# Stage A mixer: gate projection and mix-norm statistics moved inside the q/k/u projection loop, with the spatial-gating steps re-spaced

A Trainium2 kernel in raw Bass for eight cores, reviewed for correctness before it was run.

## The reference

~~~python
import jax, jax.numpy as jnp
from jax import lax
import numpy as np
D_MODEL = 2048
BATCH = 4
SEQ = 8192
DEPTH = 1
DEC_BATCH = 1
DEC_SEQ = 16384
PAST_LEN = 128
GRID_W = 64
NA_KH = 8
NA_KW = 16
H_A = 16
DH_A = 64
D_A = H_A * DH_A
H_B = 16
DH_B = 64
D_B = H_B * DH_B
CHUNK = 128
D_MIX = D_A + D_B
D_IN_MIX = 3 * D_A + 2 * D_B
D_FF = 5632
EPS = 1e-6
kernel_name = "hymba_natten_gmlp_macaron_encoder"
def rmsnorm(x, g):
    x32 = x.astype(jnp.float32)
    y = x32 * lax.rsqrt(jnp.mean(x32 * x32, axis=-1, keepdims=True) + EPS)
    return (y * g.astype(jnp.float32)).astype(x.dtype)
def swiglu(h, w_in, w_out):
    gate, up = jnp.split(h @ w_in, 2, axis=-1)
    return (jax.nn.silu(gate) * up) @ w_out
def neighbourhood_attention(q, k, v, rpb):
    b, t, h, dh = q.shape
    rows = t // GRID_W
    kh = min(NA_KH, rows)
    qg = q.reshape(b, rows, GRID_W, h, dh)
    kg = k.reshape(b, rows, GRID_W, h, dh)
    vg = v.reshape(b, rows, GRID_W, h, dh)
    r = jnp.arange(rows)
    row_start = jnp.clip(r - kh // 2, 0, rows - kh)
    key_rows = row_start[:, None] + jnp.arange(kh)[None, :]
    k_blk = jnp.take(kg, key_rows, axis=1)
    v_blk = jnp.take(vg, key_rows, axis=1)
    c = jnp.arange(GRID_W)
    col_start = jnp.clip(c - NA_KW // 2, 0, GRID_W - NA_KW)
    col_off = c[None, :] - c[:, None]
    col_valid = (c[None, :] >= col_start[:, None]) & (c[None, :] < col_start[:, None] + NA_KW)
    row_off = key_rows - r[:, None]
    ri = (row_off + NA_KH - 1)[:, None, :, None]
    ci = (jnp.clip(col_off, -(NA_KW - 1), NA_KW - 1) + NA_KW - 1)[None, :, None, :]
    bias = rpb[:, ri, ci].astype(jnp.float32)
    bias = jnp.where(col_valid[None, :, None, :], bias, -jnp.inf)
    scale = dh ** -0.5
    s = jnp.einsum('brqhd,brkwhd->bhrqkw', qg, k_blk).astype(jnp.float32) * scale + bias
    p = jax.nn.softmax(s.reshape(b, h, rows, GRID_W, kh * GRID_W), axis=-1)
    p = p.reshape(b, h, rows, GRID_W, kh, GRID_W).astype(v.dtype)
    o = jnp.einsum('bhrqkw,brkwhd->brqhd', p, v_blk)
    return o.reshape(b, t, h * dh)
def spatial_gating(u, g, gate_norm, w_s, b_s):
    b, t, _ = u.shape
    g = rmsnorm(g, gate_norm)
    gc = g.reshape(b, t // CHUNK, CHUNK, H_B, DH_B)
    mixed = jnp.einsum('hpq,bcqhd->bcphd', w_s, gc) + b_s.T[None, None, :, :, None]
    return u * mixed.reshape(b, t, D_B)
def encoder_layer(x, ffn1_norm, ffn1_w_in, ffn1_w_out, mix_norm, w_in_mix, q_norm, k_norm,
                  attn_rpb, gate_norm, w_spatial, b_spatial, out_norm_a, out_norm_b, w_out_mix,
                  ffn2_norm, ffn2_w_in, ffn2_w_out, final_norm):
    b, t, _ = x.shape
    x = x + 0.5 * swiglu(rmsnorm(x, ffn1_norm), ffn1_w_in, ffn1_w_out)
    h = rmsnorm(x, mix_norm)
    z = h @ w_in_mix
    q, k, v, u, g = jnp.split(z, [D_A, 2 * D_A, 3 * D_A, 3 * D_A + D_B], axis=-1)
    q = rmsnorm(q.reshape(b, t, H_A, DH_A), q_norm)
    k = rmsnorm(k.reshape(b, t, H_A, DH_A), k_norm)
    v = v.reshape(b, t, H_A, DH_A)
    a = neighbourhood_attention(q, k, v, attn_rpb)
    sg = spatial_gating(jax.nn.gelu(u, approximate=False), jax.nn.gelu(g, approximate=False),
                        gate_norm, w_spatial, b_spatial)
    o = jnp.concatenate([rmsnorm(a, out_norm_a), rmsnorm(sg, out_norm_b)], axis=-1) @ w_out_mix
    x = x + o
    x = x + 0.5 * swiglu(rmsnorm(x, ffn2_norm), ffn2_w_in, ffn2_w_out)
    return rmsnorm(x, final_norm)
def setup_inputs(seed: int = 0) -> dict:
    key = jax.random.key(seed)
    ks = jax.random.split(key, 22)
    f32 = jnp.float32
    def nrm(k, shape, scale):
        return jax.random.normal(k, shape, f32) * scale
    def gain(k, shape):
        return 1.0 + 0.05 * jax.random.normal(k, shape, f32)
    return {
        "x_prompt": nrm(ks[0], (BATCH, SEQ, D_MODEL), 1.0),
        "x_sample": nrm(ks[1], (DEC_BATCH, DEC_SEQ, D_MODEL), 1.0),
        "ffn1_norm": gain(ks[2], (DEPTH, D_MODEL)),
        "ffn1_w_in": nrm(ks[3], (DEPTH, D_MODEL, 2 * D_FF), D_MODEL ** -0.5),
        "ffn1_w_out": nrm(ks[4], (DEPTH, D_FF, D_MODEL), D_FF ** -0.5),
        "mix_norm": gain(ks[5], (DEPTH, D_MODEL)),
        "w_in_mix": nrm(ks[6], (DEPTH, D_MODEL, D_IN_MIX), D_MODEL ** -0.5),
        "q_norm": gain(ks[7], (DEPTH, DH_A)),
        "k_norm": gain(ks[8], (DEPTH, DH_A)),
        "attn_rpb": nrm(ks[9], (DEPTH, H_A, 2 * NA_KH - 1, 2 * NA_KW - 1), 0.1),
        "gate_norm": gain(ks[10], (DEPTH, D_B)),
        "w_spatial": nrm(ks[11], (DEPTH, H_B, CHUNK, CHUNK), CHUNK ** -0.5),
        "b_spatial": gain(ks[12], (DEPTH, H_B, CHUNK)),
        "out_norm_a": gain(ks[13], (DEPTH, D_A)),
        "out_norm_b": gain(ks[14], (DEPTH, D_B)),
        "w_out_mix": nrm(ks[15], (DEPTH, D_MIX, D_MODEL), D_MIX ** -0.5),
        "ffn2_norm": gain(ks[16], (DEPTH, D_MODEL)),
        "ffn2_w_in": nrm(ks[17], (DEPTH, D_MODEL, 2 * D_FF), D_MODEL ** -0.5),
        "ffn2_w_out": nrm(ks[18], (DEPTH, D_FF, D_MODEL), D_FF ** -0.5),
        "final_norm": gain(ks[19], (DEPTH, D_MODEL)),
    }
def reference(x_prompt, x_sample, ffn1_norm, ffn1_w_in, ffn1_w_out, mix_norm, w_in_mix, q_norm,
              k_norm, attn_rpb, gate_norm, w_spatial, b_spatial, out_norm_a, out_norm_b, w_out_mix,
              ffn2_norm, ffn2_w_in, ffn2_w_out, final_norm):
    def run(x):
        for l in range(DEPTH):
            x = encoder_layer(x, ffn1_norm[l], ffn1_w_in[l], ffn1_w_out[l], mix_norm[l], w_in_mix[l],
                              q_norm[l], k_norm[l], attn_rpb[l], gate_norm[l], w_spatial[l],
                              b_spatial[l], out_norm_a[l], out_norm_b[l], w_out_mix[l],
                              ffn2_norm[l], ffn2_w_in[l], ffn2_w_out[l], final_norm[l])
        return x
    y_prompt = run(x_prompt)
    y_sample = run(x_sample)
    return (y_prompt, y_sample)
~~~

## The kernel before

This version passed the check below.

Parts that the change does not touch are left out, as marked.

~~~python
import numpy as np
import concourse.bass as bass
import concourse.mybir as mybir
from concourse.bass_utils import run_bass_kernel_spmd
F32 = mybir.dt.float32
BF16 = mybir.dt.bfloat16
AF = mybir.ActivationFunctionType
ALU = mybir.AluOpType
D = 2048
C = 16
DFF = 5632
HC = 44
T = 512
HT = 448
NEG = -30000.0
EPS = 1e-6
NCORES = 8
NT_FULL = 12
STRICT_SAME_ENGINE = True
MASK_ENG = "dve"
class Tok:
    __slots__ = ("kind", "sem", "val", "key")
# ... lines 23 to 30 left out
class Sched:
    NDMA = 24
    SEM_MAX = 4000
    def __init__(self, nc):
# ... lines 35 to 44 left out
        self.dma_sems = [nc.alloc_semaphore(f"dq{i}") for i in range(self.NDMA)]
# ... lines 46 to 51 left out
    def _new_sem(self, e):
        self.semgen[e] += 1
        self.sem[e] = self.nc.alloc_semaphore(f"s_{e}_{self.semgen[e]}")
# ... lines 55 to 64 left out
    def _deps(self, e, reads, writes):
        for r in reads:
            if r.w is not None:
                self._dep1(e, r.w)
        for w in writes:
            if w.w is not None:
                self._dep1(e, w.w)
            for t in w.r.values():
                self._dep1(e, t)
    def _dep1(self, e, t):
        if t.kind == e:
            if e == "pe" or not STRICT_SAME_ENGINE:
                return
        self._wait(e, t)
# ... lines 79 to 94 left out
    def dma(self, q, out, in_, reads=(), writes=(), after=None):
        self._deps(q, reads, writes)
        if after is not None:
            self._wait(q, after)
        lo, hi = (0, 8) if q == "sp" else (8, self.NDMA)
# ... lines 100 to 121 left out
    def barrier(self, engines=None):
        toks = self.all_tokens()
        for e in engines or list(self.eng):
            for t in toks:
                if t.kind == e:
# ... lines 127 to 133 left out
def build_program(NT, tops, bots):
    nc = bass.Bass("TRN2", target_bir_lowering=False)
    S = Sched(nc)
    NTOK_EXT = NT * T + 512
    def dram_in(name, shape, dt=F32):
        return nc.dram_tensor(name, list(shape), dt, kind="ExternalInput").ap()
    def dram_scr(name, shape, dt):
        return nc.dram_tensor(name, list(shape), dt, kind="Internal").ap()
# ... lines 142 to 156 left out
    y = nc.dram_tensor("y", [NT, 128, C * T], F32, kind="ExternalOutput").ap()
# ... lines 158 to 169 left out
    def wr(key):
        if key not in wres:
            wres[key] = Res()
        return wres[key]
# ... lines 174 to 179 left out
    def arena(name, nbytes):
        return nc.sbuf_tensor(name, [128, nbytes // 4], F32).__enter__()
# ... lines 182 to 194 left out
    psum = [nc.psum_tensor(f"ps{i}", [128, 512], F32).__enter__()[:, :] for i in range(8)]
    ps_res = [Res(f"ps{i}") for i in range(8)]
    PS_POOLS = {"all": list(range(8)), "m": [0, 1, 7], "s": [2, 3, 4], "o": [5, 6]}
# ... lines 198 to 203 left out
    CONST = arena("const", 18 * 1024)
    XA = arena("xa", 32768)
    HA = arena("ha", 16384)
    HB = arena("hb", 16384)
    HIDA = arena("hida", 45056)
    NG = 11
    WRA = arena("wra", NG * 4096)
    MISC = arena("misc", 37 * 1024)
# ... lines 212 to 234 left out
    X = view(XA, 0, F32, [C, T])
# ... lines 236 to 238 left out
    XR = [[r] for r in X_res]
    HID = view(HIDA, 0, BF16, [HC, T])
    seg = [Res(f"seg{i}") for i in range(6)]
    MIXR = view(HIDA, 0, F32, [T])
    EPT = view(HIDA, 2048, F32, [T])
    ACCS = view(HIDA, 4096, F32, [T])
    QN = view(HIDA, 8192, BF16, [8, T])
    KN = view(HIDA, 16384, BF16, [8, T])
    SG = view(HIDA, 24576, F32, [8, T])
# ... lines 248 to 266 left out
    SQ = [malloc(F32, [T]) for _ in range(2)]
    SQ_res = [Res() for _ in range(2)]
    ACC = malloc(F32, [T])
    ACC_res = Res()
    RSTD = malloc(F32, [T])
    RSTD_res = Res()
    STMP = [malloc(F32, [T]) for _ in range(2)]
    STMP_res = [Res() for _ in range(2)]
    SGN = malloc(BF16, [8, T])
    SGN_res = Res()
    SSQ = malloc(F32, [8])
    SSQ_res = Res()
    RT = malloc(F32, [4])
    RT_res = Res()
    WM = [malloc(F32, [64]) for _ in range(2)]
# ... lines 282 to 284 left out
    GG = valloc_a(F32, [1024])
    GG_res = Res()
    GN = [valloc_a(BF16, [1024]) for _ in range(2)] + [view(HIDA, 40960 + 2048 * k, BF16, [1024]) for k in range(2)]
    GN_res = [Res(), Res(), seg[5], seg[5]]
    VTOK = [valloc_a(BF16, [8, 4, 64]) for _ in range(2)]
# ... lines 290 to 293 left out
    PT = [valloc_b(BF16, [T]) for _ in range(4)]
    PT_res = [Res() for _ in range(4)]
    RSC = valloc_b(F32, [T])
    RSC_res = Res()
    RDEN = valloc_b(F32, [T])
# ... lines 299 to 301 left out
    ACCA = valloc_b(F32, [T])
    ACCA_res = Res()
    halloc = allocator(HB, 16384)
    KP = [halloc(BF16, [2 * T]) for _ in range(2)]
    KP_res = [Res() for _ in range(2)]
    VP = [halloc(BF16, [8, 128]) for _ in range(3)]
    VP_res = [Res() for _ in range(3)]
    QP = [halloc(BF16, [T]) for _ in range(3)]
    QP_res = [Res() for _ in range(3)]
    RSTDA = halloc(F32, [T])
    RSTDA_res = Res()
    AN = ggb2.bitcast(BF16).rearrange("p (a b) -> p a b", a=8, b=T)
    AN_res = [Res() for _ in range(8)]
    TP = [wb2[:, k * 512:(k + 1) * 512].bitcast(BF16) for k in range(4)]
# ... lines 316 to 363 left out
        if conv["k"] < len(deferred):
            dst, src, key = deferred[conv["k"]]
            conv["k"] += 1
            S.dma("pool", dst, src, writes=[wr(key)], after=tok)
    def norm_stat(c, x_ap, xr, acc=None):
        w = x_ap.shape[-1]
        a, ar = acc or (ACC, ACC_res)
        if c == 0:
            S.op("act", lambda e: e.activation(out=a[:, 0:w], in_=x_ap, func=AF.Square), reads=xr, writes=[ar])
        else:
            sq, sr = SQ[c % 2], SQ_res[c % 2]
            S.op("act", lambda e: e.activation(out=sq[:, 0:w], in_=x_ap, func=AF.Square), reads=xr, writes=[sr])
            S.op("dve", lambda e: e.tensor_tensor(out=a[:, 0:w], in0=a[:, 0:w], in1=sq[:, 0:w], op=ALU.add),
                 reads=[sr, ar], writes=[ar])
    def norm_rstd(w, Dn, acc=None, rstd=None, pool="all"):
        ps, pr = ps_get(pool)
        a, ar = acc or (ACC, ACC_res)
        r, rr = rstd or (RSTD, RSTD_res)
        S.op("pe", lambda e: e.matmul(ps[:, 0:w], onesf, a[:, 0:w], start=True, stop=True),
             reads=[ar, const_res], writes=[pr])
        S.op("act", lambda e: e.activation(out=r[:, 0:w], in_=ps[:, 0:w], func=AF.Ln, bias=epsb[:, 0:1],
                                           scale=1.0 / Dn),
             reads=[pr, const_res], writes=[rr])
        S.op("act", lambda e: e.activation(out=r[:, 0:w], in_=r[:, 0:w], func=AF.Exp, scale=-0.5),
             reads=[rr], writes=[rr])
    def norm_apply(c, x_ap, xr, gcol0, out, ores, rstd=None):
        w = x_ap.shape[-1]
        rs, rr = rstd or (RSTD, RSTD_res)
        S.op("dve", lambda e: e.scalar_tensor_tensor(out=out, in0=x_ap, scalar=gv[:, gcol0 + c:gcol0 + c + 1],
                                                     in1=rs[:, 0:w], op0=ALU.mult, op1=ALU.mult),
             reads=xr + [rr, const_res], writes=ores)
    def ffn_in(f, H, H_res, W, pace, rstd=None):
        for j in range(HC):
            slot, sres = ring_load([w1i, w2i][f][j], win_s[f][j], ("win", f, j), 4096)
            sv = slot.rearrange("p (gu kc col) -> p gu kc col", gu=2, kc=16, col=128)
            psg, prg = ps_get()
            psu, pru = ps_get()
            for kc in range(16):
                S.op("pe", lambda e, kc=kc: e.matmul(psg[:, 0:W], sv[:, 0, kc, :], H[:, kc, 0:W],
                                                     start=(kc == 0), stop=(kc == 15)),
                     reads=sres + [H_res[kc]], writes=[prg])
            for kc in range(16):
                S.op("pe", lambda e, kc=kc: e.matmul(psu[:, 0:W], sv[:, 1, kc, :], H[:, kc, 0:W],
                                                     start=(kc == 0), stop=(kc == 15)),
                     reads=sres + [H_res[kc]], writes=[pru])
            st, sr = STMP[j % 2], STMP_res[j % 2]
            if rstd is None:
                S.op("act", lambda e: e.activation(out=st[:, 0:W], in_=psg[:, 0:W], func=AF.Silu), reads=[prg], writes=[sr])
            else:
                if j == 0:
                    rstd()
                S.op("dve", lambda e: e.tensor_tensor(out=st, in0=psg, in1=RSTD, op=ALU.mult),
                     reads=[prg, RSTD_res], writes=[sr])
                S.op("act", lambda e: e.activation(out=st, in_=st, func=AF.Silu), reads=[sr], writes=[sr])
                S.op("dve", lambda e: e.tensor_tensor(out=st, in0=st, in1=RSTD, op=ALU.mult),
                     reads=[sr, RSTD_res], writes=[sr])
            tok = S.op("dve", lambda e: e.tensor_tensor(out=HID[:, j, 0:W], in0=st[:, 0:W], in1=psu[:, 0:W], op=ALU.mult),
                       reads=[sr, pru], writes=[seg[j // 8]])
            if pace and j % 5 == 4:
                conv_step(tok)
    def ffn_out(f, W, side=None, every=7, hnext=None):
        n = 0
        for m in range(16):
            slot, sres = ring_load([w1o, w2o][f][m], wout_s[f][m], ("wout", f, m), 5632)
            sv = slot.rearrange("p (j col) -> p j col", j=44, col=128)
            ps, pr = ps_get("all" if side is None else "m")
            for j in range(HC):
                S.op("pe", lambda e, j=j: e.matmul(ps[:, 0:W], sv[:, j, :], HID[:, j, 0:W], start=(j == 0),
                                                   stop=(j == HC - 1)),
                     reads=sres + [seg[j // 8]], writes=[pr])
                n += 1
                if side is not None and n % every == 0:
                    next(side, None)
            S.op("dve", lambda e: e.scalar_tensor_tensor(out=Xc[m][:, 0:W], in0=ps[:, 0:W], scalar=0.5,
                                                         in1=Xc[m][:, 0:W], op0=ALU.mult, op1=ALU.add),
                 reads=[pr, X_res[m]], writes=[X_res[m]])
            if hnext is not None:
                hn, hr = hnext
                S.op("act", lambda e: e.activation(out=hn[:, m, 0:W], in_=Xc[m][:, 0:W], func=AF.Copy,
                                                   scale=gv[:, 16 + m:17 + m]), reads=[X_res[m], const_res], writes=[hr[m]])
            norm_stat(m, Xc[m][:, 0:W], [X_res[m]])
    def stage_a(i):
        halo = i == NT
        W = HT if halo else T
        H, H_res = Hb[i % 2], Hb_res[i % 2]
        HN, HN_res = Hb[(i + 1) % 2], Hb_res[(i + 1) % 2]
        WN = HT if i + 1 == NT else T
        ffn_in(0, H, H_res, W, 1 <= i < NT)
        ffn_out(0, W, hnext=(H, H_res))
        if not halo:
            for g in range(4):
                S.dma("pool", x1_s[i][:, g * 4 * T:(g + 1) * 4 * T], X[:, 4 * g:4 * g + 4, :].rearrange("p a b -> p (a b)"),
                      reads=X_res[4 * g:4 * g + 4], writes=[x1_res[i][g]])
            load_x(i + 1)
        nxt = [Xc[c][:, 0:WN] for c in range(C)]
        nblk = [min(128, W - b * 128) for b in range(4)]
        def mix_stats():
            ps, pr = ps_get()
            pt, ptr = ps_get()
            S.op("pe", lambda e: e.matmul(ps[:, 0:W], onesf, ACC[:, 0:W], start=True, stop=True),
                 reads=[ACC_res, const_res], writes=[pr])
            for b in range(4):
                M = nblk[b]
                S.op("pe", lambda e, b=b, M=M: e.matmul(pt[0:M, b:b + 1], ACC[:, b * 128:b * 128 + M], onesf[:, 0:1],
                                                        start=True, stop=True), reads=[ACC_res, const_res], writes=[ptr])
            for M, lo, hi in ([(128, 0, 4)] if W == T else [(128, 0, 3), (nblk[3], 3, 4)]):
                S.op("act", lambda e, M=M, lo=lo, hi=hi: e.activation(out=RT[0:M, lo:hi], in_=pt[0:M, lo:hi], func=AF.Ln,
                                                                      bias=epsb[0:M, 0:1], scale=1.0 / D),
                     reads=[ptr, const_res], writes=[RT_res])
                S.op("act", lambda e, M=M, lo=lo, hi=hi: e.activation(out=RT[0:M, lo:hi], in_=RT[0:M, lo:hi], func=AF.Exp,
                                                                      scale=-0.5), reads=[RT_res], writes=[RT_res])
            S.op("act", lambda e: e.activation(out=MIXR[:, 0:W], in_=ps[:, 0:W], func=AF.Ln, bias=epsb[:, 0:1],
                                               scale=1.0 / D), reads=[pr, const_res], writes=[seg[0]])
            S.op("act", lambda e: e.activation(out=MIXR[:, 0:W], in_=MIXR[:, 0:W], func=AF.Exp, scale=-0.5),
                 reads=[seg[0]], writes=[seg[0]])
            S.op("dve", lambda e: e.tensor_scalar(out=EPT[:, 0:W], in0=ps[:, 0:W], scalar1=EPS / D, scalar2=EPS * EPS,
                                                  op0=ALU.mult, op1=ALU.add), reads=[pr], writes=[seg[0]])
        def tm_weights(a):
            svs, srs = [], []
            for t in range(2):
                s, r = ring_load(wtm[a + t], wtm_s[a + t], ("wtm", a + t), 8192)
                svs.append(s.rearrange("p (kc col) -> p kc col", kc=16, col=512))
                srs.append(r)
            return svs, srs
        def tm_proj(blk, svs, srs):
            M = nblk[blk]
            pss = []
            for t in range(2):
                ps, pr = ps_get()
                for kc in range(16):
                    S.op("pe", lambda e, kc=kc: e.matmul(ps[0:M], H[:, kc, blk * 128:blk * 128 + M], svs[t][:, kc, :],
                                                         start=(kc == 0), stop=(kc == 15)),
                         reads=srs[t] + [H_res[kc]], writes=[pr])
                pss.append((ps, pr))
            return pss
        def g_gate(blk, pss):
            gn, gr = GN[blk], GN_res[blk]
            for t in range(2):
                ps, pr = pss[t]
                S.op("act", lambda e: e.activation(out=GG[:, t * 512:(t + 1) * 512], in_=ps, func=AF.Gelu,
                                                   scale=RT[:, blk:blk + 1]), reads=[pr, RT_res], writes=[GG_res])
            S.op("act", lambda e: e.activation(out=gn, in_=GG, func=AF.Square, accum_out=SSQ[:, 0:1]),
                 reads=[GG_res], writes=[gr, SSQ_res])
            S.op("act", lambda e: e.activation(out=SSQ[:, 1:2], in_=SSQ[:, 0:1], func=AF.Sqrt, bias=epsb[:, 0:1],
                                               scale=1.0 / 1024), reads=[SSQ_res, const_res], writes=[SSQ_res])
            S.op("dve", lambda e: e.reciprocal(out=SSQ[:, 2:3], in_=SSQ[:, 1:2]), reads=[SSQ_res], writes=[SSQ_res])
            S.op("dve", lambda e: e.scalar_tensor_tensor(out=gn, in0=GG, scalar=SSQ[:, 2:3], in1=ggb,
                                                         op0=ALU.mult, op1=ALU.mult),
                 reads=[GG_res, SSQ_res, const_res], writes=[gr])
        def g_spatial(blk):
            gn, gr = GN[blk], GN_res[blk]
            for c4 in range(2):
                ps, pr = ps_get()
                for cc in range(4):
                    c = c4 * 4 + cc
                    for o in range(2):
                        S.op("pe", lambda e, c=c, cc=cc, o=o: e.matmul(
                            ps[64 * o:64 * o + 64, cc * 128:(cc + 1) * 128], gn[:, c * 128 + 64 * o:c * 128 + 64 * o + 64],
                            wsT[:, 2 * c + o, :], start=True, stop=True), reads=[gr, const_res], writes=[pr])
                S.op("dve", lambda e: e.tensor_tensor(out=SG[:, c4 * 4:(c4 + 1) * 4, blk * 128:(blk + 1) * 128],
                                                      in0=ps.rearrange("p (a b) -> p a b", a=4, b=128),
                                                      in1=bsT[:, c4 * 4:(c4 + 1) * 4, :], op=ALU.add),
                     reads=[pr, const_res], writes=[seg[3 + c4]])
        chain = []
        def qk_chain(ps, pr, sq, sr, kd, c):
            ps2, pr2 = ps_get()
            rs, rr = STMP[c % 2], STMP_res[c % 2]
            S.op("pe", lambda e: e.matmul(ps2[:, 0:W], blockones, sq[:, 0:W], start=True, stop=True),
                 reads=[sr, const_res], writes=[pr2])
            S.op("dve", lambda e: e.scalar_tensor_tensor(out=rs[:, 0:W], in0=ps2[:, 0:W], scalar=1.0 / 64, in1=EPT[:, 0:W],
                                                         op0=ALU.mult, op1=ALU.add), reads=[pr2, seg[0]], writes=[rr])
            S.op("act", lambda e: e.activation(out=rs[:, 0:W], in_=rs[:, 0:W], func=AF.Ln), reads=[rr], writes=[rr])
            S.op("act", lambda e: e.activation(out=rs[:, 0:W], in_=rs[:, 0:W], func=AF.Exp, scale=-0.5),
                 reads=[rr], writes=[rr])
            dstb = QN if kd == "q" else KN
            dres = seg[1] if kd == "q" else seg[2]
            gcol = 80 if kd == "q" else 81
            S.op("dve", lambda e: e.scalar_tensor_tensor(out=dstb[:, c, 0:W], in0=ps[:, 0:W], scalar=gv[:, gcol:gcol + 1],
                                                         in1=rs[:, 0:W], op0=ALU.mult, op1=ALU.mult),
                 reads=[pr, rr, const_res], writes=[dres])
        if not halo:
            svs, srs = tm_weights(2)
            pss = tm_proj(0, svs, srs)
            mix_stats()
            for blk in range(4):
                g_gate(blk, pss)
                if blk < 3:
                    pss = tm_proj(blk + 1, svs, srs)
        for idx in range(24):
            kd, c = ("q", "k", "u")[idx // 8], idx % 8
            if halo and kd != "k":
                continue
            slot, sres = ring_load(wfm[idx], wfm_s[idx], ("wfm", idx), 2048)
            sv = slot.rearrange("p (kc col) -> p kc col", kc=16, col=128)
            ps, pr = ps_get()
            for kc in range(16):
                S.op("pe", lambda e, kc=kc: e.matmul(ps[:, 0:W], sv[:, kc, :], H[:, kc, 0:W],
                                                     start=(kc == 0), stop=(kc == 15)),
                     reads=sres + [H_res[kc]], writes=[pr])
            if kd == "u":
                while chain:
                    qk_chain(*chain.pop(0))
                st, sr = STMP[c % 2], STMP_res[c % 2]
                S.op("dve", lambda e: e.tensor_tensor(out=st, in0=ps, in1=MIXR, op=ALU.mult), reads=[pr, seg[0]], writes=[sr])
                S.op("act", lambda e: e.activation(out=st, in_=st, func=AF.Gelu), reads=[sr], writes=[sr])
                S.op("dve", lambda e: e.tensor_tensor(out=SG[:, c, :], in0=SG[:, c, :], in1=st, op=ALU.mult),
                     reads=[sr, seg[3 + c // 4]], writes=[seg[3 + c // 4]])
                norm_stat(c, SG[:, c, :], [seg[3 + c // 4]], (ACCS, seg[0]))
            else:
                if halo and c == 0:
                    mix_stats()
                sq, sr = SQ[c % 2], SQ_res[c % 2]
                S.op("act", lambda e: e.activation(out=sq[:, 0:W], in_=ps[:, 0:W], func=AF.Square), reads=[pr], writes=[sr])
                if chain:
                    qk_chain(*chain.pop(0))
                chain.append((ps, pr, sq, sr, kd, c))
                if kd == "q" and c % 2 == 1:
                    g_spatial(c // 2)
            if not halo and idx >= 9:
                for n in ((idx - 9,) if idx < 23 else (14, 15)):
                    norm_stat(n, nxt[n], XR[n])
        while chain:
            qk_chain(*chain.pop(0))
        if not halo:
            for o in range(2):
                S.dma("pool", q_s[i][64 * o:64 * o + 64, o::2, :], QN[64 * o:64 * o + 64], reads=[seg[1], qz_res[i]],
                      writes=[q_res[i]])
            t0 = 256 + i * T
            S.dma("pool", k_s[:, :, t0:t0 + T], KN, reads=[seg[2]], writes=[kv_res[2 * i + 1], kv_res[2 * i + 2]])
        else:
            S.dma("pool", k_s[:, :, 0:256], KN[:, :, 0:256], reads=[seg[2]], writes=[kv_res[0]])
            S.dma("pool", k_s[:, :, NT * T + 256:NT * T + HT], KN[:, :, 256:HT], reads=[seg[2], pad_res],
                  writes=[kv_res[2 * NT + 1]])
        svs, srs = tm_weights(0)
        for blk in range(4):
            M = nblk[blk]
            vt, vr = VTOK[blk % 2], VTOK_res[blk % 2]
            pss = tm_proj(blk, svs, srs)
            if not halo and blk == 0:
                norm_rstd(WN, D)
                norm_rstd(T, 1024, (ACCS, seg[0]), (MIXR, seg[0]))
            for t in range(2):
                ps, pr = pss[t]
                vdst = vt[0:M, 4 * t:4 * t + 4, 0:4:3, :]
                vsrc = ps[0:M].rearrange("p (a b d) -> p a b d", a=4, b=2, d=64)
                if t == 0:
                    S.op("act", lambda e: e.activation(out=vdst, in_=vsrc, func=AF.Copy, scale=RT[0:M, blk:blk + 1]),
                         reads=[pr, RT_res], writes=[vr])
                else:
                    S.op("dve", lambda e: e.tensor_scalar(out=vdst, in0=vsrc, scalar1=RT[0:M, blk:blk + 1], scalar2=None,
                                                          op0=ALU.mult), reads=[pr, RT_res], writes=[vr])
            if not halo:
                for c in range(4 * blk, 4 * blk + 4):
                    norm_apply(c, nxt[c], XR[c], 0, HN[:, c, 0:WN], [HN_res[c]])
                for c in ((), (0, 1, 2), (3, 4, 5), (6, 7))[blk]:
                    norm_apply(c, SG[:, c, :], [seg[3 + c // 4]], 72, SGN[:, c, :], [SGN_res], (MIXR, seg[0]))
            if not halo:
                t0 = 256 + i * T + blk * 128
                gran = 2 * i + 1 + blk // 2
            else:
                t0 = blk * 128 if blk < 2 else NT * T + blk * 128
                gran = 0 if blk < 2 else 2 * NT + 1
            S.dma("pool", v_s[t0:t0 + M, :], vt[0:M].rearrange("p a b d -> p (a b d)"), reads=[vr, pad_res], writes=[kv_res[gran]])
        if not halo:
            S.dma("pool", sg_s[i], SGN.rearrange("p a b -> p (a b)"), reads=[SGN_res], writes=[sg_res[i]])
        else:
            while conv["k"] < len(deferred):
                conv_step(None)
    H, H_res = Hb[0], Hb_res[0]
    INNER = [[(3, 0, 8)], [(4, 1, 8), (7, 7, 8)], [(5, 3, 8), (6, 5, 8)], [(2, 0, 6), (0, 0, 2)], [(1, 0, 4)]]
    TOP = [[(3, 0, 8)], [(4, 0, 8)], [(5, 0, 8)], [(2, 0, 6), (0, 0, 2)], [(1, 0, 4), (6, 5, 8), (7, 7, 8)]]
    BOT = [[(3, 0, 8)], [(2, 0, 8)], [(4, 1, 8), (7, 7, 8)], [(5, 3, 8), (6, 5, 8)], [(0, 0, 2), (1, 0, 4)]]
    cnt = {"s": 0}
    def head_loads(i, h):
        edge = i in tops or i in bots
        kv = kv_res[2 * i:2 * i + 4] + [pad_res]
        c = h // 2
        if h == 0 and edge:
            S.dma("pool", WM[i % 2], wmask_d[:, i * 64:(i + 1) * 64], writes=[WM_res[i % 2]])
        if h % 2 == 0:
            S.dma("pool", KP[c % 2], k_s[:, c, i * T:i * T + 2 * T], reads=kv, writes=[KP_res[c % 2]])
        S.dma("pool", QP[h % 3], q_s[i][:, h, :], reads=[q_res[i], qz_res[i]], writes=[QP_res[h % 3]])
        n = 1024 if edge else 576
        S.dma("pool", TP[h % 4][:, 0:n], tbl_s[h][:, 1600 - n:1600] if edge else tbl_s[h][:, 0:n],
              reads=[wr(("tbl", h // 4))], writes=[TP_res[h % 4]])
        S.dma("pool", VP[h % 3], v_s[i * T:i * T + 2 * T, h * 128:(h + 1) * 128].rearrange("(j p) f -> p j f", p=128),
              reads=kv, writes=[VP_res[h % 3]])
    def attn(i):
        edge = i in tops or i in bots
        banks = TOP if i in tops else BOT if i in bots else INNER
        e_off = 11 if edge else 7
        wm, wmr = WM[i % 2], WM_res[i % 2]
        pending = []
        for h in range(16):
            c, o = h // 2, h % 2
            po, qo = o * 64, 64 - o * 64
            kp, kr = KP[c % 2], KP_res[c % 2]
            vp, vr = VP[h % 3], VP_res[h % 3]
            qp, qr = QP[h % 3], QP_res[h % 3]
            tp, tr = TP[h % 4], TP_res[h % 4]
            hs = {}
            for bi, bank in enumerate(banks):
                if bi == 2 and h + 2 < 16:
                    head_loads(i, h + 2)
                pss, prs = ps_get("s")
                k = cnt["s"]
                cnt["s"] += 1
                s32, sr = S32[k % 2], S32_res[k % 2]
                pt, pr = PT[k % 4], PT_res[k % 4]
                offs, off = [], 0
                for (j, lo, hi) in bank:
                    n = (hi - lo) * 64
                    offs.append((j, lo, hi, off, n))
                    S.op("pe", lambda e, j=j, lo=lo, hi=hi, off=off, n=n: e.matmul(
                        pss[:, off:off + n], kp[:, j * 128:(j + 1) * 128], qp[:, lo * 64:hi * 64], start=True, stop=True),
                        reads=[kr, qr], writes=[prs])
                    off += n
                for (j, lo, hi, o_, n) in offs:
                    e0 = (lo + e_off - 2 * j) * 64
                    S.op("dve", lambda e, o_=o_, n=n, e0=e0: e.tensor_tensor(
                        out=s32[:, o_:o_ + n], in0=pss[:, o_:o_ + n], in1=tp[:, e0:e0 + n], op=ALU.add),
                        reads=[prs, tr], writes=[sr])
                S.op("act", lambda e, off=off: e.activation(out=pt[:, 0:off], in_=s32[:, 0:off], func=AF.Exp),
                     reads=[sr], writes=[pr])
                if edge:
                    for (j, lo, hi, o_, n) in offs:
                        S.op("dve", lambda e, j=j, lo=lo, hi=hi, o_=o_, n=n: e.tensor_tensor(
                            out=pt[:, o_:o_ + n].rearrange("p (a b) -> p a b", a=hi - lo, b=64),
                            in0=pt[:, o_:o_ + n].rearrange("p (a b) -> p a b", a=hi - lo, b=64),
                            in1=wm[:, j * 8 + lo:j * 8 + hi].unsqueeze(2).broadcast_to([128, hi - lo, 64]), op=ALU.mult),
                            reads=[pr, wmr], writes=[pr])
                def pv(offs=offs, pt=pt, pr=pr, hs=hs, vp=vp, vr=vr, bi=bi, last=bi == len(banks) - 1, c=c, o=o, po=po, qo=qo):
                    if bi == 0:
                        hs["o"] = ps_get("o")
                    pso, pro = hs["o"]
                    for q_, (j, lo, hi, o_, n) in enumerate(offs):
                        S.op("pe", lambda e, j=j, lo=lo, hi=hi, o_=o_, n=n, q_=q_: e.matmul(
                            pso[:, lo * 64:hi * 64], vp[:, j, :], pt[:, o_:o_ + n], start=(bi == 0 and q_ == 0),
                            stop=(last and q_ == len(offs) - 1)), reads=[pr, vr], writes=[pro])
                    if last:
                        S.op("act", lambda e: e.activation(out=RSC[qo:qo + 64, :], in_=pso[qo:qo + 64, :], func=AF.Ln),
                             reads=[pro], writes=[RSC_res])
                        S.op("act", lambda e: e.activation(out=RDEN[po:po + 64, :], in_=RSC[qo:qo + 64, :], func=AF.Exp,
                                                           scale=-1.0), reads=[RSC_res], writes=[RDEN_res])
                        S.op("dve", lambda e: e.tensor_tensor(out=A32[po:po + 64, :], in0=pso[po:po + 64, :],
                                                              in1=RDEN[po:po + 64, :], op=ALU.mult),
                             reads=[pro, RDEN_res], writes=[A32_res])
                        if o == 1:
                            S.op("dve", lambda e: e.tensor_scalar(out=AN[:, c, :], in0=A32, scalar1=gv[:, 64 + c:65 + c],
                                                                  scalar2=None, op0=ALU.mult),
                                 reads=[A32_res, const_res], writes=[AN_res[c]])
                            if c == 0:
                                S.op("act", lambda e: e.activation(out=ACCA, in_=A32, func=AF.Square),
                                     reads=[A32_res], writes=[ACCA_res])
                            else:
                                sq, sqr = SQ[c % 2], SQ_res[c % 2]
                                S.op("act", lambda e: e.activation(out=sq, in_=A32, func=AF.Square),
                                     reads=[A32_res], writes=[sqr])
                                S.op("dve", lambda e: e.tensor_tensor(out=ACCA, in0=ACCA, in1=sq, op=ALU.add),
                                     reads=[sqr, ACCA_res], writes=[ACCA_res])
                pending.append(pv)
                if len(pending) > 2:
                    pending.pop(0)()
                yield
        while pending:
            pending.pop(0)()
            yield
        yield
        yield
        norm_rstd(T, 1024, (ACCA, ACCA_res), (RSTDA, RSTDA_res), "s")
    def final_rstd():
        norm_rstd(T, D)
    def final_apply(i, m):
        norm_apply(m, Xc[m], XR[m], 48, Xc[m], XR[m])
        S.dma("pool", y[i][:, m * T:(m + 1) * T], Xc[m], reads=XR[m])
    def load_x1(i, m):
        S.dma("pool", Xc[m], x1_s[i][:, m * T:(m + 1) * T], reads=[x1_res[i][m // 4]], writes=XR[m])
    def stage_b(i):
        pss = {}
        def wout_mm(m):
            slot, sres = ring_load(None, wmo_s[m], ("wmo", m), 2048)
            sv = slot.rearrange("p (kc col) -> p kc col", kc=16, col=128)
            psb, prb = ps_get()
            psa, pra = ps_get()
            for kc in range(8):
                S.op("pe", lambda e, kc=kc: e.matmul(psb, sv[:, 8 + kc, :], SGN[:, kc, :], start=(kc == 0), stop=(kc == 7)),
                     reads=sres + [SGN_res], writes=[prb])
            for kc in range(8):
                S.op("pe", lambda e, kc=kc: e.matmul(psa, sv[:, kc, :], AN[:, kc, :], start=(kc == 0), stop=(kc == 7)),
                     reads=sres + [AN_res[kc]], writes=[pra])
            pss[m] = (psa, pra, psb, prb)
        def wout_evac(m):
            psa, pra, psb, prb = pss.pop(m)
            st, sr = STMP[m % 2], STMP_res[m % 2]
            S.op("dve", lambda e: e.tensor_tensor(out=st, in0=psa, in1=RSTDA, op=ALU.mult),
                 reads=[pra, RSTDA_res], writes=[sr])
            S.op("dve", lambda e: e.tensor_tensor(out=st, in0=psb, in1=st, op=ALU.add), reads=[prb, sr], writes=[sr])
            S.op("dve", lambda e: e.tensor_tensor(out=Xc[m], in0=st, in1=Xc[m], op=ALU.add),
# ... lines 762 to 766 left out
        if i > 0:
            final_rstd()
            for m in range(16):
                final_apply(i - 1, m)
                load_x1(i, m)
                if m >= 5 and m % 2 == 1:
                    k = (m - 5) // 2
                    wout_mm(k + 1)
# ... lines 775 to 838 left out
def window_mask(grow0, NT, seq_of_row):
    m = np.zeros((2, NT, 8, 8), np.float32)
    for i in range(NT):
        for b in range(8):
            G = grow0 + 8 * i + b
# ... lines 844 to 855 left out
def make_core_inputs(x_all, NT, grow0, seq_of_row, nrows_total, wts, consts):
    t0 = grow0 * 64
    own = x_all[t0:t0 + NT * T]
    halo = np.zeros((HT, D), np.float32)
    if grow0 - 4 >= 0:
        halo[0:256] = x_all[t0 - 256:t0]
    if grow0 + 8 * NT + 3 <= nrows_total:
        halo[256:HT] = x_all[t0 + NT * T:t0 + NT * T + HT - 256]
    d = dict(wts)
    d.update(xin=fm_tiles(own), xh=np.ascontiguousarray(halo.reshape(HT, C, 128).transpose(2, 1, 0)).reshape(128, C * HT),
             wmask=window_mask(grow0, NT, seq_of_row))
    return d
def unpack_y(yt, NT):
    return yt.reshape(NT, 128, C, T).transpose(0, 3, 2, 1).reshape(NT * T, D)
def prep_weights(ffn1_norm, ffn1_w_in, ffn1_w_out, mix_norm, w_in_mix, q_norm, k_norm, attn_rpb, gate_norm,
# ... lines 871 to 880 left out
    gv = np.concatenate([
        fm(ffn1_norm[0], 16), fm(mix_norm[0], 16), fm(ffn2_norm[0], 16), fm(final_norm[0], 16),
        fm(out_norm_a[0], 8), fm(out_norm_b[0], 8),
        np.tile(np.asarray(q_norm[0], f32), 2)[:, None], np.tile(np.asarray(k_norm[0], f32), 2)[:, None]], axis=1)
# ... lines 885 to 897 left out
_PROG = {}
def edge_tiles(NT, cores, seqs):
    tops, bots = set(), set()
    for g in cores:
        for st, ln in seqs:
            for i in range(NT):
                if g + 8 * i == st:
                    tops.add(i)
                if g + 8 * i + 8 == st + ln:
                    bots.add(i)
    assert not tops & bots
    return tops, bots
SEQS = [(0, 128), (128, 128), (256, 128), (384, 128), (512, 256)]
def get_program(NT):
    if NT not in _PROG:
        _PROG[NT] = build_program(NT, *edge_tiles(NT, [96 * c for c in range(NCORES)], SEQS))
    return _PROG[NT]
def _seq_full(G):
    if G < 0 or G >= 768:
        return (-1000, 8)
    if G < 512:
# ... lines 919 to 935 left out
~~~

## The change

Stage A used to run the token-major gate projection before the feature-major q/k/u loop, so the PE reached the mix-norm statistics and the ScalarE gate work early. This version starts with q projections, takes the statistics at the first q chunk, and runs the four gate blocks at `idx == 4`, where each `g_gate` overlaps further matmuls. The four `g_spatial` calls move to `idx` 5 to 8, one per chunk, so their inputs are ready when the PE reaches them. The arithmetic is meant to stay the same.

~~~diff
--- before.py
+++ after.py
@@ -540,20 +540,16 @@
             gcol = 80 if kd == "q" else 81
             S.op("dve", lambda e: e.scalar_tensor_tensor(out=dstb[:, c, 0:W], in0=ps[:, 0:W], scalar=gv[:, gcol:gcol + 1],
                                                          in1=rs[:, 0:W], op0=ALU.mult, op1=ALU.mult),
                  reads=[pr, rr, const_res], writes=[dres])
-        if not halo:
-            svs, srs = tm_weights(2)
-            pss = tm_proj(0, svs, srs)
-            mix_stats()
-            for blk in range(4):
-                g_gate(blk, pss)
-                if blk < 3:
-                    pss = tm_proj(blk + 1, svs, srs)
         for idx in range(24):
             kd, c = ("q", "k", "u")[idx // 8], idx % 8
             if halo and kd != "k":
                 continue
+            if idx == 4:
+                svs, srs = tm_weights(2)
+                for blk in range(4):
+                    g_gate(blk, tm_proj(blk, svs, srs))
             slot, sres = ring_load(wfm[idx], wfm_s[idx], ("wfm", idx), 2048)
             sv = slot.rearrange("p (kc col) -> p kc col", kc=16, col=128)
             ps, pr = ps_get()
             for kc in range(16):
@@ -569,17 +565,17 @@
                 S.op("dve", lambda e: e.tensor_tensor(out=SG[:, c, :], in0=SG[:, c, :], in1=st, op=ALU.mult),
                      reads=[sr, seg[3 + c // 4]], writes=[seg[3 + c // 4]])
                 norm_stat(c, SG[:, c, :], [seg[3 + c // 4]], (ACCS, seg[0]))
             else:
-                if halo and c == 0:
+                if c == 0 and (halo or kd == "q"):
                     mix_stats()
                 sq, sr = SQ[c % 2], SQ_res[c % 2]
                 S.op("act", lambda e: e.activation(out=sq[:, 0:W], in_=ps[:, 0:W], func=AF.Square), reads=[pr], writes=[sr])
                 if chain:
                     qk_chain(*chain.pop(0))
                 chain.append((ps, pr, sq, sr, kd, c))
-                if kd == "q" and c % 2 == 1:
-                    g_spatial(c // 2)
+                if not halo and 5 <= idx <= 8:
+                    g_spatial(idx - 5)
             if not halo and idx >= 9:
                 for n in ((idx - 9,) if idx < 23 else (14, 15)):
                     norm_stat(n, nxt[n], XR[n])
         while chain:
~~~

## The check

The check is the build for the chip, then a run in the instruction-level simulator with its race detector on. The run must end, and the outputs must be finite and agree with the reference within bounds. The ways it can end:

A. it passes
B. a data race: two accesses to the same memory (SBUF, PSUM or DRAM) that nothing orders, a PSUM bank conflict among them
C. a semaphore race: a wait that different increments can meet, or an increment or clear that is not ordered with a wait and can change what the wait sees
D. deadlock or hang: instructions wait on each other for ever, whether the build finds the cycle, the simulator stops, or the run times out
E. NaN or inf turns up in an output or on the way
F. wrong values: finite, but they differ from the reference by more than the check allows
G. a read of memory that was never written or still holds another tile's data, or an access out of bounds
H. the build refuses the kernel: no space, an operand or instruction that the hardware rules do not allow, or a check of the builder such as low-precision accumulation
I. the chip stops the program with an error

## The review, before the run

**PSUM banks held by `chain` (highest risk).** `qk_chain` is deferred by one chunk. `chain.append((ps, pr, sq, sr, kd, c))` keeps a PSUM bank live until the next chunk's `chain.pop(0)`. The last step of `qk_chain` still reads the raw projection through `in0=ps[:, 0:W]`. Nothing reserves that bank. It is safe only while fewer than eight `ps_get()` calls separate the projection's own `ps_get()` from the final read. The body of `ps_get` is not shown; with `"all": list(range(8))` and one counter per pool it is taken to be round robin.

Before the change, the longest path was an odd q chunk:
- the chunk's `ps` is bank b;
- the previous chunk's `ps2` is b+1;
- `g_spatial` takes b+2 and b+3;
- the next `ps` is b+4 and the chunk's own `ps2` is b+5.

That stays inside eight banks.

After the change, from chunk 3:
- `idx == 3`: `ps` = b, and `qk_chain` for chunk 2 takes `ps2` = b+1. Chunk 3 is appended. No `g_spatial` runs, because of `5 <= idx <= 8`.
- `idx == 4`: `for blk in range(4): g_gate(blk, tm_proj(blk, svs, srs))` makes 4 × 2 = 8 calls, b+2 to b+9.
- The seventh call, block 3 with t = 0, is b+8, which is bank b again.

The matmul there has `start=(kc == 0)`. The Trainium skill's PSUM page says such a matmul overwrites its outputs. Bank b then holds gate projections, with 128 tokens on partitions and 512 gate channels along the free dimension.

Chunk 3's `qk_chain` is popped later in `idx == 4`. Its `sq` is correct, since it was saved in `SQ[1]` and nothing in the gate phase touches it. The inverse RMS is therefore right, but it multiplies the wrong `ps`. `QN[:, 3, :]` becomes transposed gate data, and `q_s` heads 6 and 7 are wrong for all 512 tokens of every non-halo tile.

**Would anything catch it earlier?** The PE write waits for the recorded reader, the ScalarE `Square`. The later VectorE read waits for the new PE write through `pr`. It also waits for `rr`, which ScalarE produces after the `Gelu` that read bank b. Every access is ordered, so no race or collision is reported. The bank has been written, so no NaN arises. The values have ordinary magnitude, so `Exp` stays finite.

**Size of the error.** Scores for two of 16 heads come from unrelated queries. That corrupts 128 of the 1024 normalised attention channels, with an error about as large as the signal. Through `w_out_mix` this adds error variance of about 128 × 1.26 / 2048 ≈ 0.08, against a residual variance of about 2. The output is off by roughly 15 to 20 percent, far beyond bf16 noise.

**Checked and found safe.**
- Other deferred chunks: chunk 4 and later see at most five allocations before their read. Chunk 0 sees two more from `mix_stats`.
- `mix_stats` runs once per tile: at q chunk 0, or at k chunk 0 for the halo. It precedes the use of `RT` in `g_gate` and of `EPT` in the first `qk_chain`.
- `ACC` is not restarted by `norm_stat(n, nxt[n], ...)` until `idx >= 9`, after its last mix reader.
- Halo: q chunks `continue` before `if idx == 4`, and `g_spatial` has `not halo`.
- `g_spatial(idx - 5)` covers blocks 0 to 3 once each, after all `GN` writes. `SG` is complete before u starts at `idx == 16`.
- Weight ring: two 16 KiB loads take 8 of 11 groups, and no other load falls between them and their last use, as before.
- `GN[2]` and `GN[3]` in `seg[5]`, `SG` in `seg[3]` and `seg[4]`, and `QN` in `seg[1]` do not overlap.
- Semaphores and waits come from the same `Sched` rules, with no cycle: the PE waits only on operations already issued.

**Least trust:** the gate loop under `if idx == 4`, entered with one projection still pending in `chain`. Only a `ps_get` that is not a plain rotation would save it.

Chances: A 4, B 1.5, C 0.5, D 1, E 0.5, F 91, G 0.5, H 0.5, I 0.5.

Forecast: F

## The result

The version gave wrong values.

~~~text
output 0 (4, 8192, 2048): relative error 1.958e-01 (under 2e-2 is asked for); farthest at (2, 4832, 1305): -0.30008310079574585 for 1.7025803327560425
output 1 (1, 16384, 2048): relative error 1.952e-01 (under 2e-2 is asked for); farthest at (0, 5071, 1122): -1.502906084060669 for -0.07485039532184601
~~~

## The repair

A later version passed the same check. Against the failing version:

~~~diff
--- before.py
+++ after.py
@@ -542,19 +542,22 @@
                                                          in1=rs[:, 0:W], op0=ALU.mult, op1=ALU.mult),
                  reads=[pr, rr, const_res], writes=[dres])
         for idx in range(24):
             kd, c = ("q", "k", "u")[idx // 8], idx % 8
             if halo and kd != "k":
                 continue
             if idx == 4:
                 svs, srs = tm_weights(2)
                 for blk in range(4):
-                    g_gate(blk, tm_proj(blk, svs, srs))
+                    pss = tm_proj(blk, svs, srs)
+                    while chain:
+                        qk_chain(*chain.pop(0))
+                    g_gate(blk, pss)
             slot, sres = ring_load(wfm[idx], wfm_s[idx], ("wfm", idx), 2048)
             sv = slot.rearrange("p (kc col) -> p kc col", kc=16, col=128)
             ps, pr = ps_get()
             for kc in range(16):
                 S.op("pe", lambda e, kc=kc: e.matmul(ps[:, 0:W], sv[:, kc, :], H[:, kc, 0:W],
                                                      start=(kc == 0), stop=(kc == 15)),
                      reads=sres + [H_res[kc]], writes=[pr])
             if kd == "u":
                 while chain:
~~~

## Why

**Fault.** The change put eight bank requests between a projection and its last reader. `qk_chain` runs one chunk late. `chain.append((ps, pr, sq, sr, kd, c))` stores a PSUM bank that no code shown reserves, and the last step of `qk_chain` reads it through `in0=ps[:, 0:W]`. The bank holds its contents only until the pool comes round to it again. The pool `"all": list(range(8))` has eight banks. The body of `ps_get` is left out above, so a plain rotation is inferred.

**Count.**
- At `idx == 3`, q chunk 3 takes bank b. The popped `qk_chain` for chunk 2 takes b+1, and chunk 3 is appended.
- At `idx == 4`, the line `g_gate(blk, tm_proj(blk, svs, srs))` runs for four blocks. Each `tm_proj` calls `ps_get()` twice, which gives b+2 to b+9.
- The seventh call, block 3 with `t` = 0, gets b+8, which is bank b. Its first matmul has `start=(kc == 0)` and replaces chunk 3's projection.
- The chunk's own `ps` (b+10) and the `ps2` (b+11) of chunk 3's `qk_chain` follow. Only then is chunk 3's `ps` read.

**Why no ordering check objects.** When the overwriting matmul is issued, the only recorded reader of chunk 3's projection is ScalarE's `Square`. The VectorE read has not been issued, so `_deps` cannot make the PE wait for it. When that read is issued it waits for the newest writer of `pr`, which is now the gate matmul. Every access is ordered, but the value is the wrong one.

**Why the numbers are finite.** `sq` was saved in `SQ[1]` beforehand, so the inverse RMS is right. It multiplies gate projections that lie with tokens on partitions. `QN[:, 3, :]` feeds heads 6 and 7 through `q_s[i][64 * o:64 * o + 64, o::2, :]`. Two of sixteen heads attend with unrelated queries in every non-halo tile. Both outputs pass through the same code, which fits their nearly equal errors, 1.958e-01 and 1.952e-01.

**Repair.** The lines that cure it are `while chain:` and `qk_chain(*chain.pop(0))`, placed after block 0's projection. Chunk 3 now sees b+1, b+2, b+3 and its own `ps2` at b+4 before its final read, so bank b is intact. Later calls give blocks 1 and 2 the banks b+5 to b+8. Block 2 with `t` = 1 is the next to get bank b, and the VectorE read is by then a recorded reader for which that write waits. This puts the read ahead of the overwrite and does not merely quiet a check.

Splitting `pss = tm_proj(blk, svs, srs)` from `g_gate(blk, pss)` only makes room for the drain between them. Placing the drain after block 0's matmuls, and not before them, is not needed for correctness: it would be right there too (not run). For blocks 1 to 3 the loop finds `chain` empty, and the ordinary `if chain:` at `idx == 4` then finds nothing to do.

The repair leaves the moved `mix_stats` and the re-spaced `g_spatial(idx - 5)` as they were, and that version passes. Neither is at fault.

**Not settled.** No run above inspects `QN`, heads 6 and 7 alone, or the bank numbers. The message gives only errors in the final outputs.

## On a chip

The same wrong values would be expected on a chip: the Trainium skill's PSUM page says a matmul that opens an accumulation group overwrites the elements it writes, and the kernel's own waits order the overwrite before the late read. No collision or error would be expected to announce it, since the accesses do not overlap in time; this rests on the code and that page, and no run on a chip is shown.

## The review in hindsight

The review was right. The deciding step was to treat the deferred `chain` entry as the owner of a bank and count requests up to its last read: "The seventh call, block 3 with t = 0, is b+8, which is bank b again." It then asked which other checker could fire first, and found every access ordered and every value finite, which separated F from B, E and G. The repair, which drains `chain` before block 1, agrees with the place it named.

One real flaw lies in the size estimate. "about 128 × 1.26 / 2048 ≈ 0.08, against a residual variance of about 2" uses a factor of 1.26 and a variance of 2 that are not derived. The result fell inside the predicted range, but those two numbers were not established. The forecast did not need them: two wrong heads of sixteen are far above a bound of 2e-2.

## What to carry to other kernels

When work is moved into a software-pipelined loop, list what the pipeline holds across the insertion point, and count the allocations from the shared rotating pool up to each held buffer's last read. If the count, without the held buffer's own allocation, reaches the pool size, the buffer can be overwritten before that read. Where dependencies are recorded as operations are issued, a reader issued after the overwrite simply waits for the new writer, so a race detector can stay silent while the values are wrong. Draining the pending item before the inserted block used up the rotation cured it here; the count has to be made again after such a move.
